# A change to a kernel

A Trainium2 kernel in Tile. Each change is traced through the code before it is run; then its result is given, and at the end why.

## The inputs

From the reference program:

~~~python
D_MODEL = 2048
BATCH = 1
SEQ = 512
DEPTH = 2
SSM_WIDTH = D_MODEL // 2
SSM_GROUP = 16
SSM_GROUPS = SSM_WIDTH // SSM_GROUP
SSM_STATE = 64
ATTN_WIDTH = D_MODEL - SSM_WIDTH
HEAD_DIM = 64
ATTN_HEADS = ATTN_WIDTH // (2 * HEAD_DIM)
MIX_WIDTH = SSM_WIDTH + ATTN_WIDTH
IN_WIDTH = 2 * SSM_WIDTH + 4 * ATTN_WIDTH
ROPE_THETA = 10000.0
Q_BLOCK = 128
NORM_EPS = 1e-6
DT_MIN = 1e-3
DT_MAX = 1e-1
kernel_name = "hybrid_s5_diffattn_adaln_trunk"
~~~

The reference program's inputs, by name, type and shape:

~~~text
x: float32 [1, 512, 2048]
c: float32 [1, 2048]
positions: int32 [1, 512]
norm_g: float32 [2, 2048]
w_ada: float32 [2, 2048, 6144]
b_ada: float32 [2, 6144]
w_in: float32 [2, 2048, 6144]
w_out: float32 [2, 2048, 2048]
ssm_a_re: float32 [2, 64, 64]
ssm_a_im: float32 [2, 64, 64]
ssm_b_re: float32 [2, 64, 64, 16]
ssm_b_im: float32 [2, 64, 64, 16]
ssm_c_re: float32 [2, 64, 16, 64]
ssm_c_im: float32 [2, 64, 16, 64]
ssm_d: float32 [2, 64, 16]
ssm_log_step: float32 [2, 64]
w_glu: float32 [2, 1024, 2048]
b_glu: float32 [2, 2048]
lam_q1: float32 [2, 64]
lam_k1: float32 [2, 64]
lam_q2: float32 [2, 64]
lam_k2: float32 [2, 64]
sub_g: float32 [2, 128]
final_g: float32 [2048]
~~~

## The kernel

This version passes the check below. Parts that the changes do not touch are left out, as marked.

~~~python
import math
from contextlib import ExitStack
import numpy as np
import concourse.bass as bass
import concourse.tile as tile
from concourse import mybir
from concourse._compat import with_exitstack
F32 = mybir.dt.float32
F32R = mybir.dt.float32r
BF16 = mybir.dt.bfloat16
I32 = mybir.dt.int32
AF = mybir.ActivationFunctionType
ALU = mybir.AluOpType
AX = mybir.AxisListType
DEPTH = 2
D = 2048
S = 512
P = 128
KT = D // P
NG = 64
EPS = 1e-6
NEG = -1.0e30
MAGIC = 12582912.0
PP_NG = 0
PP_BA = PP_NG + DEPTH * 16
PP_BG = PP_BA + DEPTH * 32
PP_SG = PP_BG + DEPTH * 16
PP_C = PP_SG + DEPTH
PP_ARE = PP_C + 16
PP_AIM = PP_ARE + DEPTH * NG
PP_W = PP_AIM + DEPTH * NG
CS_ID = 0
CS_MASK = CS_ID + P
CS_INVF = CS_MASK + P
CS_SG1 = CS_INVF + 1
CS_SG2 = CS_SG1 + 1
CS_SGR = CS_SG2 + 1
CS_TAP = CS_SGR + 1
CS_W = CS_TAP + P
UL = 32 + 16 + 48 + 16 + 32
NR = 2
NH = 4
SHARED = 8192
SIDE = 2560
WARM = 80
def idle(n):
    for _ in range(3 * n):
        yield
class Prog:
    def __init__(self, ctx, tc, io):
# ... lines 51 to 53 left out
        sp = ctx.enter_context(tc.tile_pool(name="sb", bufs=1))
        pp = ctx.enter_context(tc.tile_pool(name="ps", bufs=1, space=bass.MemoryType.PSUM))
        dp = ctx.enter_context(tc.tile_pool(name="dr", bufs=1, space=bass.MemoryType.DRAM))
        self.sp = sp
        self.hth = sp.tile([P, KT, S], F32R, name="hth")
        self.htl = sp.tile([P, KT, S], F32R, name="htl")
        self.hi = [sp.tile([P, 1024], F32R, name=f"hi{i}") for i in range(NH)]
        self.lo = [sp.tile([P, 1024], F32R, name=f"lo{i}") for i in range(NH)]
        self.TOT = 52992 - 2 * KT * S - 2 * NH * 1024 - SHARED - SIDE
        self.sb = sp.tile([P, self.TOT], F32, name="sb")
        self.top = 0
        self.bank = [pp.tile([P, 512], F32, name=f"bk{i}") for i in range(8)]
        self.sc = self.bank[5:7]
        self.uD = [dp.tile([1024, 512], F32, name=f"uD{i}") for i in range(DEPTH)]
        self.yD = [dp.tile([NG, P, 64], F32, name=f"yD{i}") for i in range(DEPTH)]
        self.kD = [dp.tile([112 + NG * 2048], F32, name=f"kD{i}") for i in range(DEPTH)]
        self.vD = [dp.tile([S, 1024], F32, name=f"vD{i}") for i in range(DEPTH)]
        self.yaD = [dp.tile([8, P, 512], F32, name=f"yaD{i}") for i in range(DEPTH)]
        self.xD = dp.tile([S, D], F32, name="xD")
        self.zD = [dp.tile([8, P, 512], F32, name=f"zD{i}") for i in range(DEPTH)]
        self.csD = dp.tile([2, 32, 512], F32, name="csD")
# ... lines 75 to 77 left out
        self.steps = 0
        self.raw = [self.alloc(1024) for _ in range(NR)]
        self.raw_at, self.raw_used = {}, {}
        self.n_dma = self.n_split = self.n_done = 0
        self.n_units = DEPTH * UL
    def alloc(self, n):
        a = self.top
        self.top += n
        assert self.top <= self.TOT, (self.top, self.TOT)
        return a
    def v(self, off, n):
        return self.sb[:, off:off + n]
    def shared(self, n, dt, name):
        return self.sp.tile([P, n], dt, name=name, tag="shared")
    def side(self, dt, name):
        self.sd = self.sp.tile([P, SIDE], dt, name=name, tag="side")
    def v2(self, off, n):
        return self.sd[:, off:off + n]
    def act(self, out, in_, func, **kw):
        self.nc.scalar.activation(out=out, in_=in_, func=func, **kw)
    def tt(self, out, a, b, op):
        self.nc.vector.tensor_tensor(out=out, in0=a, in1=b, op=op)
    def ts(self, out, a, s1, op0, s2=None, op1=None):
        if op1 is None:
            self.nc.vector.tensor_scalar(out=out, in0=a, scalar1=s1, scalar2=None, op0=op0)
        else:
            self.nc.vector.tensor_scalar(out=out, in0=a, scalar1=s1, scalar2=s2, op0=op0, op1=op1)
    def stt(self, out, a, s, b, op0, op1):
        self.nc.vector.scalar_tensor_tensor(out=out, in0=a, scalar=s, in1=b, op0=op0, op1=op1)
    def dma(self, out, in_):
        self.nc.gpsimd.dma_start(out=out, in_=in_)
    def mm(self, out, l, r, a, z):
        return self.nc.tensor.matmul(out, lhsT=l, rhs=r, start=a, stop=z)
    def mm3(self, ps, lh, ll, rh, rl, first, last):
        self.mm(ps, lh, rh, first, False)
        self.mm(ps, lh, rl, False, False)
        self.mm(ps, ll, rh, False, last)
    def tr(self, out, in_):
        return self.nc.tensor.transpose(out, in_, self.ident)
    def exp_acc(self, out, x, t, w):
        k, r, p = t
        M = ALU.mult
        A = ALU.add
# ... lines 121 to 137 left out
    def sincos(self, co, si, x, t):
        n, z, s, c, q = t
        M = ALU.mult
        A = ALU.add
# ... lines 142 to 171 left out
    def rsqrt(self, y, x, t):
        for _ in self.rsqrt_ops(y, x, t):
            pass
    def rsqrt_ops(self, y, x, t):
        M = ALU.mult
# ... lines 177 to 190 left out
    def cmul(self, orr, oi, ar, ai, br, bi, t):
        M = ALU.mult
        self.tt(orr, ar, br, M)
        self.tt(t, ai, bi, M)
        self.tt(orr, orr, t, ALU.subtract)
        yield from idle(1)
        self.tt(oi, ar, bi, M)
        self.tt(t, ai, br, M)
        self.tt(oi, oi, t, ALU.add)
    def step(self, pe=None, evac=None, units=1, first=False):
        self.steps += 1
        if first:
            self._evacs()
        due = [f for n, f in self.deferred if n <= self.steps]
# ... lines 205 to 217 left out
    def _evacs(self):
        evacs, self.evacs = self.evacs, []
        for f in evacs:
            f()
    def spawn(self, prio, g, early=False):
        if not early:
            next(g)
        self.bg.append((prio, g))
        self.bg.sort(key=lambda e: e[0])
    def busy(self, g):
        return any(e[1] is g for e in self.bg)
    def _phase(self):
        for e in list(self.bg):
            try:
                next(e[1])
            except StopIteration:
                self.bg.remove(e)
    def later(self, n, f):
        self.deferred.append((self.steps + n, f))
    def drain(self, g):
        while self.busy(g):
            self.step(units=0)
    def raw_of(self, u):
        return self.raw_at.get(u, self.raw[u % NR])
    def stream_ahead(self, most=99):
        nc = self.nc
        while True:
            moved = False
            u = self.n_dma
            if u < self.n_units and self.raw_used.get(self.raw_of(u), -1) < self.n_split:
                self.raw_used[self.raw_of(u)] = u
                nc.sync.dma_start(out=self.v(self.raw_of(u), 1024), in_=self.io["w"][u])
                self.n_dma += 1
                moved = True
            if most and self.n_split < self.n_dma and self.n_split < self.n_done + NH:
                most -= 1
                u = self.n_split
                raw = self.v(self.raw_of(u), 1024)
                h = self.hi[u % NH]
                self.act(h, raw, AF.Copy)
                self.tt(self.lo[u % NH], raw, h.bitcast(F32), ALU.subtract)
                self.n_split += 1
                moved = True
            if not moved:
                return
    def unit(self, u):
        assert self.n_done <= u < self.n_split, (self.n_done, u, self.n_split)
        return self.hi[u % NH], self.lo[u % NH]
class Names:
    pass
def build(ctx, tc, io):
    q = Prog(ctx, tc, io)
    nc = q.nc
    M, A, SUB = ALU.mult, ALU.add, ALU.subtract
    v = q.v
    bank = q.bank
    hth, htl = q.hth, q.htl
    cst = q.alloc(CS_W)
    par = q.alloc(PP_W)
    q.ident = v(cst + CS_ID, P)
    idm = v(q.alloc(128), 128).bitcast(BF16)
    idb, maskb = idm[:, 0:P], idm[:, P:]
    ones = v(q.alloc(P), P)
    cos_o, sin_o = q.alloc(512), q.alloc(512)
    COS, SIN = v(cos_o, 512), v(sin_o, 512)
    cs_o = q.alloc(16)
    mod_o = [(q.alloc(16), q.alloc(16)) for _ in range(DEPTH)]
    lam_o = q.alloc(DEPTH)
    sgl_o = q.alloc(DEPTH)
    bgh_o = q.alloc(DEPTH * 8)
    small_o = q.alloc(64)
    aRaw = [q.alloc(1024) for _ in range(2)]
    aAcc = q.alloc(512)
    R5 = q.alloc(4416)
    RA = q.top
    RAN = q.TOT - q.top
    v2 = q.v2
    def pc(col, n=1):
        return v(par + col, n)
    def cc(col, n=1):
        return v(cst + col, n)
    def layout(base, limit, **sizes):
        r = Names()
        o = base
        for name, (count, n) in sizes.items():
            got = []
            for _ in range(count):
                got.append(o)
                o += n
            setattr(r, name, got if count > 1 else got[0])
        assert o <= base + limit, (o - base, limit)
        return r
    ra = layout(RA, RAN, x=(2, 512), za=(2, 512), v=(1, 512), p0=(1, 768), p1=(1, 1024),
                wt0=(1, 384), wt1=(1, 512), of=(1, 512), sw=(1, 512), sm=(2, 32))
    ra.p, ra.wt = [ra.p0, ra.p1], [ra.wt0, ra.wt1]
    qa_o, kb_o, kl_o = [0, 512], [1024, 1536], 2048
    s5 = layout(R5, 4416, U=(2, 512), BE=(2, 384), K=(2, 128), D=(2, 128), PR=(1, 512),
                PI=(1, 512), GR=(1, 512), GI=(1, 512), A8=(1, 64))
    s5.g1, s5.g2 = s5.GR, s5.GI
    s5.run = (((v2, 0, 0, 7), (v2, 2048, 7, 1)), ((v, ra.of, 0, 7), (v2, 2192, 7, 1)))
    s5.A, s5.T = ra.p[0], ra.wt[0] - 128
    s5.tab = [RA + 2048 + 64 * i for i in range(24)]
    s5.tw = RA + 3584
    sh = layout(0, SHARED, X=(1, NG * 65), A=(1, 1024), B=(2, 1024))
    gl = layout(R5, 4416, gate=(1, D), g=(2, 512), zs=(2, 512))
    yst_o = [RA + 2048 + 512 * i for i in range(8)]
    no = layout(RA, RAN, xn=(3, D), ssq=(4, 8), t=(4, 4))
    no.hf, no.ot = [0, 512], [1024, 1536]
    ut_o = no.ot
    fg_o = no.xn[2]
    vst_o = [no.xn[0] + 512 * i for i in range(4)]
    ada_o = [RA, RA + 1024]
    nc.sync.dma_start(out=v(cst, CS_W), in_=io["cst"])
    nc.sync.dma_start(out=v(par, PP_W), in_=io["par"])
    xt = [q.shared(4 * D, F32, "x0")]
    q.side(F32, "sd0")
    def xv(st, c0=0, n=D):
        return xt[0][:, st * D + c0:st * D + c0 + n]
    x_in = io["x"]
    for st in range(4):
        nc.sync.dma_start(out=xv(st), in_=x_in[st * P:(st + 1) * P, :])
    nc.vector.memset(ones, 1.0)
    nc.vector.tensor_copy(out=idb, in_=cc(CS_ID, P))
    nc.vector.tensor_copy(out=maskb, in_=cc(CS_MASK, P))
    t16 = v(small_o, 16)
    q.act(t16, pc(PP_C, 16), AF.Tanh, scale=0.5)
    q.stt(v(cs_o, 16), t16, 1.0, pc(PP_C, 16), A, M)
    q.ts(v(cs_o, 16), v(cs_o, 16), 0.5, M)
    def setup_gen():
        yield from idle(6)
        tw = [v(RA + 128 * i, 128) for i in range(10)]
        posi = v(RA + 1280, 128).bitcast(I32)
        for b in range(4):
            q.dma(posi[b * 32:(b + 1) * 32, :], io["positions"][0, b * 128:(b + 1) * 128].partition_broadcast(32))
        lv = v(RA + 1408, DEPTH * 256)
        q.dma(lv, io["lam"].partition_broadcast(P))
        yield from idle(2)
        nc.vector.tensor_copy(out=tw[0], in_=posi)
        q.ts(tw[0], tw[0], cc(CS_INVF), M)
        yield from idle(1)
        yield from q.sincos(tw[6], tw[7], tw[0], tw[1:6])
        yield from idle(1)
        for b in range(4):
            for i, w in enumerate((tw[6], tw[7])):
                q.dma(q.csD[i, :, b * 128:(b + 1) * 128], w[b * 32:(b + 1) * 32, :])
        yield from idle(2)
        for b in range(4):
            for i, w in enumerate((COS, SIN)):
                q.dma(w[b * 32:(b + 1) * 32, :], q.csD[i])
        lv4 = lv.rearrange("p (l f d) -> p l f d", l=DEPTH, f=4)
        lp = v(RA + 128, DEPTH * 128)
        lp4 = lp.rearrange("p (l f d) -> p l f d", l=DEPTH, f=2)
        q.tt(lp4, lv4[:, :, 0:2, :], lv4[:, :, 2:4, :], M)
        ls = v(small_o + 16, 2 * DEPTH)
        nc.vector.tensor_reduce(out=ls, in_=lp.rearrange("p (a d) -> p a d", d=64), axis=AX.X, op=A)
        le = v(small_o + 20, 2 * DEPTH)
        yield from q.exp_acc(le, ls, [v(small_o + 24 + 4 * i, 4) for i in range(3)], 4)
        for l in range(DEPTH):
            li = 0.8 - 0.6 * math.exp(-0.3 * l)
            q.tt(v(lam_o + l, 1), v(small_o + 20 + 2 * l, 1), v(small_o + 21 + 2 * l, 1), SUB)
            q.ts(v(lam_o + l, 1), v(lam_o + l, 1), li, A, -1.0, M)
            q.ts(v(sgl_o + l, 1), pc(PP_SG + l), 0.5 * (1.0 - li), M)
            q.ts(v(bgh_o + 8 * l, 8), pc(PP_BG + 16 * l + 8, 8), 0.5, M)
        zz = v(RA + 1024, 112)
        nc.vector.memset(zz[0:1, :], 0.0)
        for l in range(DEPTH):
            q.dma(q.kD[l][0:112].unsqueeze(0), zz[0:1, :])
        yield from idle(2)
        q.ts(SIN, SIN, cc(CS_SGR), M)
    def ada_acc(raw, h, acc=None, first=False):
        for k in range(2):
            kk = 2 * h + k
            t = raw[:, 512 * k:512 * k + 512]
            a = v(aAcc, 512) if acc is None else acc[k]
            if kk == 0 or first:
                q.ts(a, t, v(cs_o + kk, 1), M)
            else:
                q.stt(a, t, v(cs_o + kk, 1), a, M, A)
    def ada_sum(c):
        b = bank[4]
        if c < 8:
            for k in range(4):
                q.mm(b[:, k:k + 1], v(aAcc + P * k, P), ones[:, 0:1], True, True)
        else:
            q.mm(b, ones, v(aAcc, 512), True, True)
    def ada_out(l, c):
        b = bank[4]
        if c < 8:
            k0 = 4 * (c % 4)
            f_o, s_o = mod_o[l]
            bb = pc(PP_BA + 32 * l + 16 * (c // 4) + k0, 4)
            if c < 4:
                q.tt(v(s_o + k0, 4), b[:, 0:4], bb, A)
            else:
                q.tt(v(f_o + k0, 4), b[:, 0:4], bb, A)
                q.stt(v(f_o + k0, 4), v(f_o + k0, 4), 1.0, pc(PP_NG + 16 * l + k0, 4), A, M)
        else:
            g0 = gl.gate + (c - 8) * 512
            q.tt(v(g0, 512), b, v(g0, 512), A)
    def ada_gen(l, chunks, ring, per, gate=False, late=0):
        units = [(c, h) for c in chunks for h in range(8)]
        def load(i):
            if i < len(units):
                c, h = units[i]
                nc.sync.dma_start(out=v(ring[i % len(ring)], 1024), in_=io["wada"][l, c, h])
        if gate:
            q.dma(v(gl.gate, D), io["bgate"][l].partition_broadcast(P))
        for i in range(len(ring)):
            load(i)
        yield
        yield
        yield
        def acc(i, n):
            for k in range(i, i + n):
                ada_acc(v(ring[k % len(ring)], 1024), units[k][1])
                load(k + len(ring))
        i = 0
        while i < len(units):
            c, h = units[i]
            n = per if isinstance(per, int) else per[i // 8]
# ... lines 438 to 447 left out
            if h + n == 8:
                if i == len(units):
                    yield from idle(late)
                yield
# ... lines 452 to 458 left out
    def norm_ops(st, ncol):
        y, xx, t = (v(no.t[i] + st, 1) for i in range(3))
        nc.vector.tensor_reduce(out=xx, in_=v(no.ssq[st], ncol), axis=AX.X, op=A)
        yield
        q.ts(xx, xx, 1.0 / D, M, EPS, A)
        yield
        yield from q.rsqrt_ops(y, xx, t)
    def norm_stats(st, ncol):
        for _ in norm_ops(st, ncol):
            pass
        return v(no.t[0] + st, 1)
    woven = [iter(())]
    def hb_norm(st):
        q.act(v(no.xn[st % 3], D), xv(st), AF.Copy, scale=v(no.t[0] + st, 1))
    TB = (7, 0, 1, 4)
    def hb_trans(xn, tb):
        for kb in range(4):
            for k in range(4):
                q.tr(bank[tb[kb]][:, k * P:(k + 1) * P], xn[:, (4 * kb + k) * P:(4 * kb + k + 1) * P])
    def hb_scale(l, kbs=range(4)):
        f_o, s_o = mod_o[l]
        for kb in kbs:
            for k in range(4):
                kk = 4 * kb + k
                t, x = v2(512 * kb + k * P, P), bank[TB[kb]][:, k * P:(k + 1) * P]
                if kb % 2 == 0:
                    q.act(t, x, AF.Identity, scale=v(f_o + kk, 1), bias=v(s_o + kk, 1))
                else:
                    q.ts(t, x, v(f_o + kk, 1), M, v(s_o + kk, 1), A)
                    next(woven[0], 0)
    def hb_split(st, kbs=(0, 2, 1, 3)):
        for kb in kbs:
            dh = hth[:, 4 * kb:4 * kb + 4, st * P:(st + 1) * P]
            dl = htl[:, 4 * kb:4 * kb + 4, st * P:(st + 1) * P]
            hf3 = v2(512 * kb, 512).rearrange("p (k s) -> p k s", k=4)
            q.act(dh, hf3, AF.Copy)
            q.tt(dl, hf3, dh.bitcast(F32), SUB)
            next(woven[0], 0)
    S5 = [Names() for _ in range(DEPTH)]
    for o in S5:
        o.d = o.u = o.r = o.v = 0
        o.done = o.read = False
    def s5_load_be(l, j, lo):
        q.dma(v(s5.BE[j % 2], 384), io["be"][l, j, :, lo:lo + 384])
    def s5_load_u(l, j):
        src = q.uD[l][j * P:(j + 1) * P, :].rearrange("(g q) (s c) -> (q s) g c", q=16, c=64)
        q.dma(v(s5.U[j % 2], 512).rearrange("p (g c) -> p g c", c=64), src)
    def tab3(o):
        return v(o, 512).rearrange("p (g t) -> p g t", t=8)
    def s5_prep(l):
        T = [v(x, 64) for x in s5.tab]
        are, aim = pc(PP_ARE + NG * l, NG), pc(PP_AIM + NG * l, NG)
        lst, step, xr, th, er, co, si = T[0:7]
        q.dma(lst, io["lstep"][l].partition_broadcast(P))
# ... lines 513 to 521 left out
        PR, PI, GR, GI, TW = (tab3(x) for x in (s5.PR, s5.PI, s5.GR, s5.GI, s5.tw))
# ... lines 523 to 528 left out
        q.tt(den, den, t0, A)
        nc.vector.reciprocal(out=den, in_=den)
        yield from idle(1)
        q.tt(fr, nr, are, M)
# ... lines 533 to 539 left out
        yield from idle(1)
        nc.vector.tensor_copy(out=PR[:, :, 0], in_=a1r)
        nc.vector.tensor_copy(out=PI[:, :, 0], in_=a1i)
        for n in (1, 2, 4):
            ar = PR[:, :, n - 1].unsqueeze(2).to_broadcast([P, NG, n])
            ai = PI[:, :, n - 1].unsqueeze(2).to_broadcast([P, NG, n])
            yield from q.cmul(PR[:, :, n:2 * n], PI[:, :, n:2 * n], ar, ai, PR[:, :, 0:n], PI[:, :, 0:n], TW[:, :, 0:n])
            yield from idle(1)
        nc.vector.tensor_copy(out=GR[:, :, 0], in_=fr)
        nc.vector.tensor_copy(out=GI[:, :, 0], in_=fi)
        frb = fr.unsqueeze(2).to_broadcast([P, NG, 7])
        fib = fi.unsqueeze(2).to_broadcast([P, NG, 7])
# ... lines 552 to 555 left out
    def s5_gen(l):
        o = S5[l]
        GR, GI = tab3(s5.GR), tab3(s5.GI)
        s5_load_be(l, 0, 0)
        q.dma(v(s5.D[0], 128), io["ssm_d"][l, 0:P].partition_broadcast(P))
        yield from idle(1)
        nc.vector.memset(o.X[:, :, 0], 0.0)
        yield from idle(1)
        IC = [[None] * 8 for _ in range(2)]
        for i in range(2):
            for f, a, g0, n in s5.run[i]:
                t = f(a, 144 * n).rearrange("p (g e) -> p g e", e=144)
                q.act(t[:, :, 0:P], q.ident.unsqueeze(1).to_broadcast([P, n, P]), AF.Copy)
                for g in range(n):
                    IC[i][g0 + g] = t[:, g]
        yield from idle(1)
        def place(g):
            return (q.sc + [bank[4]])[g // 3], (P if g >= 6 else 0) + (g % 3) * 144
        def wide(b):
            n = 3 if b < 2 else 2
            o0 = P if b == 2 else 0
            return (q.sc + [bank[4]])[b][:, o0:o0 + 144 * n].rearrange("p (g e) -> p g e", e=144)
        def built(j):
            kk = v(s5.K[j % 2], 128)
# ... lines 580 to 588 left out
            for b in range(3):
                w3 = wide(b)
                g0, n = 3 * b, w3.shape[1]
                q.act(o.B[j % 2][:, P * g0:P * (g0 + n)].rearrange("p (g e) -> p g e", e=P), w3[:, :, 0:P], AF.Copy)
            o.r = j + 1
        for j in range(8):
# ... lines 595 to 599 left out
            R = o.A[j % 2]
# ... lines 601 to 619 left out
            for g in range(8):
                b, c0 = place(g)
                q.mm(b[:, c0:c0 + 144], R[:, g * P:(g + 1) * P], IC[j % 2][g], True, True)
            yield
        while o.v < 6:
# ... lines 625 to 629 left out
    def s5_state_gen(l):
        o = S5[l]
        todo = got = 0
        while o.v < 8:
            yield
            if todo > o.v:
                j = o.v
                q.act(o.X[:, 8 * j:8 * j + 8, 1:65], bank[3].rearrange("p (g c) -> p g c", c=64), AF.Copy)
                o.v = j + 1
            if got < 8 and o.d > got and o.v >= got - 1:
                s5_load_u(l, got)
                got += 1
                def there(n=got):
                    o.u = n
# ... lines 644 to 646 left out
            if j < 8 and o.u > j and o.r > j:
                U = v(s5.U[j % 2], 512)
                for g in range(8):
                    q.mm(bank[3][:, g * 64:(g + 1) * 64], o.B[j % 2][:, g * P:(g + 1) * P],
                         U[:, g * 64:(g + 1) * 64], True, True)
                todo = j + 1
            yield
        X = o.X
        PR, PI = tab3(s5.PR), tab3(s5.PI)
# ... lines 656 to 668 left out
        def load_m(j):
            base = q.kD[l][16384 * j:16384 * (j + 1)]
            src = bass.AP(base.tensor, base.offset, [[16, P], [2048, 8], [1, P]])
            q.dma(o.B[j % 2].rearrange("p (g f) -> p g f", g=8), src)
# ... lines 673 to 676 left out
        def gelu(j):
            b = bank[3 - j % 2]
            g1, g2 = v(s5.g1, 512), v(s5.g2, 512)
            q.act(g1, b, AF.Square)
            q.act(g1, g1, AF.Copy, scale=0.044715, bias=1.0)
            q.tt(g1, g1, b, M)
            q.act(g1, g1, AF.Tanh, scale=math.sqrt(2.0 / math.pi))
            q.stt(g2, g1, 1.0, b, A, M)
            dst = q.yD[l][8 * j:8 * j + 8].rearrange("g r c -> r g c")
            q.dma(dst, g2.rearrange("p (g c) -> p g c", c=64))
        for j in range(8):
# ... lines 688 to 692 left out
            O = o.A[j % 2]
# ... lines 694 to 707 left out
            U = v(s5.U[j % 2], 512)
            for g in range(8):
                q.mm(b[:, g * 64:(g + 1) * 64], Mb[:, g], U[:, g * 64:(g + 1) * 64], True, False)
                q.mm(b[:, g * 64:(g + 1) * 64], O[:, g * P:(g + 1) * P], X[:, 8 * j + g, 0:64], False, True)
            yield
        o.read = True
        yield
        gelu(7)
        o.done = True
        yield
        yield
    def attn_gen(l, h):
        n = h % 2
        V, Z = v(ra.v, 512), v(ra.za[n], 512)
        KL = v2(kl_o, 512)
        OF = v(ra.of, 512)
# ... lines 724 to 728 left out
        def pt(i):
            return v(ra.p[i % 2], 1024 if i % 2 else 768).rearrange("p (m k) -> p m k", m=2)
        def scores(i):
            N = (i + 1) * P
            assert S5[l].r == 8
            for m in range(2):
                qa, r = v2(qa_o[m] + i * P, P), slice(64 * m, 64 * m + 64)
                q.mm(q.sc[m][:, 0:N], qa, v2(kb_o[m], N), True, False)
                q.mm(q.sc[m][:, 0:N], qa[r], KL[r, 0:N], False, False)
                q.mm(q.sc[m][:, i * P:N], idb, maskb, False, True)
        def softmax(i):
            N = (i + 1) * P
            assert S5[l].read
            for m in range(2):
                nc.vector.tensor_reduce(out=nmx[:, m:m + 1], in_=q.sc[m][:, 0:N], axis=AX.X, op=ALU.max)
            q.ts(nmx, nmx, -0.125, M)
            for m in range(2):
                q.act(pt(i)[:, m, 0:N], q.sc[m][:, 0:N], AF.Exp, scale=0.125, bias=nmx[:, m:m + 1],
                      accum_out=ssum[:, 2 * i + m:2 * i + m + 1])
        def mix(i):
            N = (i + 1) * P
            nc.vector.reciprocal(out=ngc, in_=s1[:, i, 1:2])
            q.stt(ngc, s1[:, i, 0:1], v(lam_o + l, 1), ngc, M, M)
            q.stt(pt(i)[:, 0, 0:N], pt(i)[:, 1, 0:N], ngc, pt(i)[:, 0, 0:N], M, A)
        def turn(i):
            for j in range(i + 1):
                q.tr(bank[7][:, j * P:(j + 1) * P], pt(i)[:, 0, j * P:(j + 1) * P])
        def turned(i):
            assert S5[l].done
            N = (i + 1) * P
            q.act(v(ra.wt[i % 2], N), bank[7][:, 0:N], AF.Copy)
        def values(i):
            assert S5[l].done
            b = bank[2][:, i * P:(i + 1) * P]
            for j in range(i + 1):
                q.mm(b, v(ra.wt[i % 2] + j * P, P), V[:, j * P:(j + 1) * P], j == 0, j == i)
        def valued(i):
            oi = OF[:, i * P:(i + 1) * P]
            q.act(oi, bank[2][:, i * P:(i + 1) * P], AF.Copy)
            q.act(v(ra.wt[i % 2], P), oi, AF.Square, accum_out=ssq[:, i:i + 1])
        for t in range(10):
            if t == 1:
                q.dma(V.rearrange("p (j e) -> p j e", j=4),
                      q.vD[l][:, h * P:(h + 1) * P].rearrange("(j p) e -> p j e", p=P))
            if 0 <= t - 2 < 4:
                mix(t - 2)
            if t == 8:
                nc.vector.reciprocal(out=t_a, in_=s1[:, :, 0])
                q.tt(t_b, t_a, t_a, M)
                q.tt(t_b, t_b, ssq, M)
                q.ts(t_b, t_b, 1.0 / P, M, EPS, A)
                q.rsqrt(t_c, t_b, ssq)
                q.tt(t_c, t_c, t_a, M)
                for i in range(4):
                    q.act(OF[:, i * P:(i + 1) * P], OF[:, i * P:(i + 1) * P], AF.Copy, scale=t_c[:, i:i + 1])
            yield
            for lag, f in ((3, turned), (4, valued), (1, softmax)):
                if 0 <= t - lag < 4:
                    f(t - lag)
            if t == 9:
                q.stt(Z, bank[2], v(sgl_o + l, 1), Z, M, M)
                q.dma(q.yaD[l][h], Z)
            yield
            for lag, f in ((0, scores), (3, values), (2, turn)):
                if 0 <= t - lag < 4:
                    f(t - lag)
            if t == 8:
                for i in range(4):
                    q.tr(bank[2][:, i * P:(i + 1) * P], OF[:, i * P:(i + 1) * P])
            yield
    ring = [v(a, 1024) for a in aRaw + [R5, R5 + 1024, RA, RA + 1024, RA + 4096, RA + 5120]] + [v2(no.ot[0], 1024)]
    order = [(c, h) for c in range(8) for h in range(8)]
    acc2 = ((v(aAcc, 512), v2(2048, 512)), (COS, SIN))
    PEH = {c: (3, 6) if c % 2 else (3,) for c in range(8)}
    PEH[0] = tuple(range(8))
    FB = (2, 3, 5, 6)
    FU = (7, 0)
    def first_load(i):
        if i < len(order):
            c, h = order[i]
            nc.sync.dma_start(out=ring[i % len(ring)], in_=io["wada"][0, c, h])
    row_o = no.hf[0]
    def first_out(c):
        f_o, s_o = mod_o[0]
        for o, b0, c0 in ((f_o, 16, 0), (s_o, 0, 2)):
            d = v(o + 2 * c, 2)
            q.tt(d, bank[4][:, 4 * c + c0:4 * c + c0 + 2], pc(PP_BA + b0 + 2 * c, 2), A)
        d = v(f_o + 2 * c, 2)
        q.stt(d, d, 1.0, pc(PP_NG + 2 * c, 2), A, M)
    def first_mod(k):
        f_o, s_o = mod_o[0]
        x = xT[:, :, k, :]
        t = v2(no.hf[k % 2], 512)
        hi, lo = hth[:, k], htl[:, k]
        f, sft = v(f_o + k, 1), v(s_o + k, 1)
        q.act(t.rearrange("p (s c) -> p s c", s=4), x, AF.Identity, scale=f, bias=sft)
        q.act(hi, t, AF.Copy)
        q.tt(lo, t, hi.bitcast(F32), SUB)
    def first_rows(c):
        wh, wl = q.unit(3 * (c // 2) + 2 * (c % 2))
        for st in range(4):
            for k in range(2):
                kk = 2 * c + k
                q.mm3(bank[FB[st]], hth[:, kk, st * P:(st + 1) * P], htl[:, kk, st * P:(st + 1) * P],
                      wh[:, k * 512:(k + 1) * 512], wl[:, k * 512:(k + 1) * 512], kk == 0, kk == KT - 1)
        q.n_done += 1 - c % 2
    def first_ucols(c, a):
        wh, wl = q.unit(3 * (c // 2) + 1)
        for k in range(2):
            kk = 2 * c + k
            c0 = (kk % 4) * 256 + a * P
            q.mm3(bank[FU[a]], wh[:, c0:c0 + P], wl[:, c0:c0 + P], hth[:, kk], htl[:, kk], kk == 0, kk == KT - 1)
        if a == 1:
            q.n_done += 2 * (c % 2)
    def first_part(i):
        c, h = order[i]
        r = ring[i % len(ring)]
        if h in PEH[c]:
            for a in range(2):
                q.mm(bank[1][0:1, :], v(cs_o + 2 * h + a, 1), r[:, 512 * a:512 * a + 512], h == PEH[c][0] and a == 0, len(PEH[c]) == 8 and h == 7 and a == 1)
        else:
            ada_acc(r, h, acc2[c % 2], h == min(set(range(8)) - set(PEH[c])))
        first_load(i + len(ring))
    def first_sum(c):
        for a in range(2 if len(PEH[c]) < 8 else 0):
            q.mm(bank[1][0:1, :], ones[:, 0:1], acc2[c % 2][a], False, a == 1)
    def first_turn(c):
        row = v2(row_o, 512)[0:1, :]
        q.act(row, bank[1][0:1, :], AF.Copy)
        for k in range(4):
            q.mm(bank[4][:, 4 * c + k:4 * c + k + 1], row[:, P * k:P * k + P], ones[0:1, 0:1], True, True)
    for i in range(len(ring)):
        first_load(i)
    q.stream_ahead(0)
    prep = s5_prep(0)
    def more_prep(n):
        for _ in range(3 * n):
            next(prep, 0)
    for i in range(WARM):
        q.mm(bank[1][:, 0:256], idb, idm, True, True)
    more_prep(10)
    for st in range(4):
        q.act(hth[:, 4 * st:4 * st + 4].rearrange("p k s -> p (k s)"), xv(st), AF.Square, accum_out=v(no.ssq[st], 1))
    y4, x4, t4 = (v(no.t[i], 4) for i in range(3))
    q.ts(x4, v(no.ssq[0], 32).rearrange("p (s c) -> p s c", c=8)[:, :, 0], 1.0 / D, M, EPS, A)
    q.rsqrt(y4, x4, t4)
    xT = xt[0].rearrange("p (s k c) -> p s k c", s=4, k=KT)
    def x_norm(st):
        q.act(xv(st), xv(st), AF.Copy, scale=y4[:, st:st + 1])
    todo = []
    at = [0]
    def parts(n):
        for _ in range(n):
            i = at[0]
            if i == len(order):
                return
            c, h = order[i]
            at[0] += 1
            if i % 16 in (9, 10) or i > 16 and i % 16 == 1:
                q.stream_ahead(1)
            if todo and h == 4:
                todo.pop(0)()
            first_part(i)
            if h == 7:
                first_sum(c)
    parts(4)
    x_norm(0)
    for st in range(4):
        tb = ((0, 2, 3, 5), (6, 7, 0, 2))[st % 2]
        if st < 3:
            x_norm(st + 1)
        hb_trans(xv(st), tb)
        for kb in range(4):
            q.act(xv(st, 512 * kb, 512), bank[tb[kb]], AF.Copy)
        parts(1)
    more_prep(99)
    for c in range(8):
        parts(8 * c + 8 - at[0])
        if todo:
            todo.pop(0)()
        parts(2)
        if c == 7:
            q.stream_ahead(1)
        first_turn(c)
        if todo:
            todo.pop(0)()
        first_out(c)
        for k in (2 * c, 2 * c + 1):
            first_mod(k)
        todo += [lambda c=c: first_rows(c), lambda c=c: first_ucols(c, 0), lambda c=c: first_ucols(c, 1)]
    while todo:
        todo.pop(0)()
    rot = [0]
    def next_bank():
        rot[0] += 1
        return bank[rot[0] % 2]
    vn = [0]
    def layer(l):
        u0 = l * UL
        last = l == DEPTH - 1
        o = S5[l]
        def rows3(b, st, wh, wl, kks, w, first, fin):
            for k, kk in enumerate(kks):
                q.mm3(b, hth[:, kk, st * P:(st + 1) * P], htl[:, kk, st * P:(st + 1) * P],
                      wh[:, k * w:(k + 1) * w], wl[:, k * w:(k + 1) * w],
                      first and k == 0, fin and k == len(kks) - 1)
        def v_out(b, st, cb):
            t = v2(ut_o[vn[0] % 2], 256)
            vn[0] += 1
            q.act(t, b, AF.Copy)
            q.dma(q.vD[l][st * P:(st + 1) * P, cb * 256:(cb + 1) * 256], t)
        VB = (2, 7, 0, 1, 5, 6) if l == 0 else (0, 1, 2, 7, 5, 6)
        def v_bank(st, cb):
            i = 4 * (cb - (2 if l == 0 else 1)) + st
            assert i < 4 or o.r == 8
            return bank[VB[i % 6]][:, 0:256]
        def v_step(un, cb, kc):
            def pe():
                wh, wl = q.unit(un)
                for st in (2, 3, 1, 0) if l > 0 and cb == 1 and kc == 0 else range(4):
                    rows3(v_bank(st, cb), st, wh, wl, range(4 * kc, 4 * kc + 4), 256, kc == 0, kc == 3)
            def evac():
                for st in range(4):
                    v_out(v_bank(st, cb), st, cb)
            q.step(pe, evac if kc == 3 else None)
        def u_out(j, b):
            ut = v2(ut_o[j % 2], 512)
            q.act(ut.rearrange("p (s c) -> p s c", s=8),
                  b.rearrange("p (c s) -> p s c", s=8)[:, ::-1, :], AF.Copy)
            q.dma(q.uD[l][j * P:(j + 1) * P, :], ut)
            def there():
                o.d = j + 1
            q.later(2, there)
        def start_s5():
            t = q.shared(SHARED, F32, f"ss{l}")
            o.X = t[:, sh.X:sh.X + NG * 65].rearrange("p (g c) -> p g c", c=65)
            o.A = [t[:, sh.A:sh.A + 1024], v(s5.A, 1024)]
            o.T = v(s5.T, 1024)
            o.B = [t[:, b:b + 1024] for b in sh.B]
            o.gen = s5_gen(l)
            o.sgen = s5_state_gen(l)
            q.spawn(1, o.gen, True)
            q.spawn(2, o.sgen, True)
        start_s5()
        phase = Names()
        phase.out = False
        def ada_chain():
            if not last:
                yield from ada_gen(l + 1, (4, 5), aRaw, 1)
            while not o.done:
                yield from idle(1)
            yield from ada_gen(l, (8, 9, 10, 11), aRaw, 1, True)
            if not last:
                yield from ada_gen(l + 1, (0, 1), aRaw, 1)
                while not phase.out:
                    yield from idle(1)
                yield from ada_gen(l + 1, (2, 3, 6, 7), aRaw + ada_o, 2)
        if l == 0:
            q.spawn(5, setup_gen(), True)
        rest = ada_chain()
        q.spawn(3, rest, True)
        def col_units(un, b, lh, ll, kn=KT, evac=None):
            nu = kn // 8
            for hf in range(nu):
                def pe():
                    wh, wl = q.unit(un + hf)
                    for k in range(8):
                        kk = 8 * hf + k
                        q.mm3(b, wh[:, k * P:(k + 1) * P], wl[:, k * P:(k + 1) * P], lh[:, kk], ll[:, kk],
                              kk == 0, kk == kn - 1)
                q.step(pe, evac if hf == nu - 1 else None)
            return un + nu
        if l == 0:
            def first_out():
                for st in range(4):
                    t = v(vst_o[st], 512)
                    q.act(t, bank[FB[st]], AF.Copy)
                    q.dma(q.vD[0][st * P:(st + 1) * P, 0:512], t)
            q.evacs += [lambda: u_out(0, bank[FU[0]]), lambda: u_out(1, bank[FU[1]]), first_out]
# ... lines 1008 to 1019 left out
            def z_out(j=j, b=b):
                zs = v(ra.za[j % 2], 512)
                q.act(zs, b, AF.Tanh, scale=0.5)
                q.stt(zs, zs, 1.0, b, A, M)
                q.dma(q.zD[l][j], zs)
            un = col_units(un, b, hth, htl, evac=z_out)
        def rope(kind):
            x, sw = v(ra.x[kind], 512), v(ra.sw, 512)
            q.tt(x, x, COS, M)
            q.tt(sw, sw, SIN, M)
            q.tt(x, x, sw, A)
        def qk_split(kind):
            x = v(ra.x[kind], 512)
            for m in range(2):
                r, far = slice(64 * m, 64 * m + 64), slice(64 - 64 * m, 128 - 64 * m)
                if kind == 0:
                    kb = v2(kb_o[m], 512)
                    q.act(kb[r], x[r], AF.Copy)
                    q.act(kb[far], x[r], AF.Copy)
                    q.tt(v2(kl_o, 512)[r], x[r], kb[r].bitcast(F32), SUB)
                else:
                    qa = v2(qa_o[m], 512)
                    q.act(qa[r], x[r], AF.Copy)
                    q.tt(qa[far], x[r], qa[r].bitcast(F32), SUB)
        def glu_gen(hgth, hgtl):
            y4 = q.yD[l].rearrange("g (s e) c -> g s e c", e=16)
            stage = gl.g + gl.zs
            def load(j):
                for e in range(2):
                    nc.sync.dma_start(
                        out=v(stage[j % 4], 512)[64 * e:64 * e + 64, :].rearrange("p (s c) -> p s c", c=64),
                        in_=y4[:, :, 2 * j + e, :])
# ... lines 1052 to 1054 left out
            for j in range(8):
                g = v(stage[j % 4], 512)
                q.act(hgth[:, j], g, AF.Copy, scale=0.5)
                q.stt(hgtl[:, j], g, 0.5, hgth[:, j].bitcast(F32), M, SUB)
                if j < 4:
# ... lines 1060 to 1062 left out
        for h in range(8):
            if h == 6:
                assert o.done and not q.busy(o.gen) and not q.busy(o.sgen)
                gt = q.shared(8192, F32R, f"gt{l}").rearrange("p (a k s) -> p a k s", a=2, k=8)
                hgth, hgtl = gt[:, 0], gt[:, 1]
                gg = glu_gen(hgth, hgtl)
                q.spawn(4, gg, True)
            for kind in range(3):
                b = next_bank()
                def qk_out(b=b, kind=kind):
                    x, sw = v(ra.x[kind], 512), v(ra.sw, 512)
                    q.act(x, b, AF.Copy)
                    for a in range(4):
                        nc.sync.dma_start(out=sw[a * 32:(a + 1) * 32, :], in_=x[(a ^ 1) * 32:((a ^ 1) + 1) * 32, :])
                    q.later(2 - kind, lambda: rope(kind))
                    q.later(3 - kind, lambda: qk_split(kind))
                def za_out(b=b, h=h):
                    z = v(ra.za[h % 2], 512)
                    q.act(z, b, AF.Tanh, scale=0.5)
                    q.stt(z, z, 1.0, b, A, M)
                    q.spawn(0, attn_gen(l, h))
# ... lines 1084 to 1086 left out
        def next_of_3():
            turns[0] += 1
            return bank[(0, 1, 3)[turns[0] % 3]]
        def z_load(j):
            q.dma(v(gl.zs[j % 2], 512), q.zD[l][j])
        def ys_split(j):
            t = v(gl.g[j % 2], 512)
            q.act(hth[:, j], t, AF.Copy, scale=0.25)
            q.stt(htl[:, j], t, 0.25, hth[:, j].bitcast(F32), M, SUB)
        def ya_load():
            for k in range(8):
                nc.sync.dma_start(out=v(yst_o[k], 512), in_=q.yaD[l][k])
        def ya_split(k):
            t = v(yst_o[k], 512)
            q.act(hth[:, 8 + k], t, AF.Copy)
            q.tt(htl[:, 8 + k], t, hth[:, 8 + k].bitcast(F32), SUB)
        z_load(0)
        z_load(1)
        for j in range(8):
# ... lines 1106 to 1111 left out
            def a_out(j=j, ysr=ysr, zs=zs, ba=ba):
                q.stt(ysr, ba.rearrange("p (s c) -> p c s", s=8), pc(PP_BG + 16 * l + j),
                      zs.rearrange("p (c s) -> p c s", s=8), A, M)
            def b_out(j=j, ysr=ysr, th=zs, bb=bb):
                q.act(th, bb, AF.Tanh, scale=0.5, bias=v(bgh_o + 8 * l + j, 1))
                q.stt(ysr, th.rearrange("p (s c) -> p c s", s=8), 1.0, ysr, A, M)
                ys_split(j)
                if j < 6:
                    z_load(j + 2)
# ... lines 1121 to 1124 left out
            if j >= 6:
                q.evacs.append(lambda j=j: [ya_split(k) for k in range(4 * (j - 6) + 2, 4 * (j - 6) + 4)])
        phase.out = True
        q.side(F32, f"sd{l + 1}")
        if not last:
            def later_prep():
                yield from idle(2)
                yield from s5_prep(l + 1)
            prep = later_prep()
            q.spawn(4, prep, True)
        xt[0] = q.shared(4 * D, F32, f"x{l + 1}")
        xs = x_in if l == 0 else q.xD
        for st in range(4):
            nc.gpsimd.dma_start(out=xv(st), in_=xs[st * P:(st + 1) * P, :])
        def out_evac(b, st, cb, c0, w):
            t = v2(no.ot[st % 2] if cb < 4 else 2048 + 256 * (st % 2), w)
            x = xv(st, c0, w)
            q.tt(t, b, v(gl.gate + c0, w), M)
            q.tt(x, x, t, A)
            q.act(t, x, AF.Square, accum_out=v(no.ssq[st] + cb, 1))
        for cb in range(4):
            w = 512 if cb < 3 else 256
            c0 = 512 * cb
            bs = [bank[i][:, 0:w] for i in ((0, 1, 2, 3), (5, 6, 7, 0), (1, 2, 3, 5), (6, 7, 0, 1))[cb]]
            nu = 8 if cb < 3 else 4
            kp = 16 // nu
            for hh in range(nu):
                def pe():
                    wh, wl = q.unit(un)
                    for st in range(4):
                        rows3(bs[st], st, wh, wl, range(hh * kp, (hh + 1) * kp), w, hh == 0, hh == nu - 1)
                def evac(bs=bs, cb=cb, c0=c0, w=w):
                    for st in range(4):
                        out_evac(bs[st], st, cb, c0, w)
                q.step(pe, evac if hh == nu - 1 else None, first=cb > 0 and hh == 0)
                un += 1
        assert not q.busy(rest) and (last or not q.busy(prep))
        if not last:
            q.raw_at = {un + 6: aRaw[0], un + 7: aRaw[1]}
        c0 = 1792
        LB = (2, 3, 5, 6)
        if last:
            q.dma(v(fg_o, D), io["final_g"].partition_broadcast(P))
        def last_cols(st, hh):
            wh, wl = q.unit(un + hh)
            rows3(bank[LB[st]][:, 0:256], st, wh, wl, range(4 * hh, 4 * hh + 4), 256, hh == 0, hh == 3)
        def row_out(st):
            out_evac(bank[LB[st]][:, 0:256], st, 4, c0, 256)
            if not last:
                nc.gpsimd.dma_start(out=q.xD[st * P:(st + 1) * P, :], in_=xv(st))
        def row_norm(st):
            norm_stats(st, 5)
            hb_norm(st)
        def row_fin(st):
            row_out(st)
            y = norm_stats(st, 5)
            xn = v(no.xn[st % 2], D)
            q.stt(xn, xv(st), y, v(fg_o, D), M, M)
            nc.sync.dma_start(out=io["out"][st * P:(st + 1) * P, :], in_=xn)
        def cols(st):
            q.step(lambda: [last_cols(st, hh) for hh in range(4)], units=0)
        def turn_rows(st):
            q.step(lambda: hb_trans(v(no.xn[st % 3], D), TB), units=0)
        if last:
            for st in range(3):
# ... lines 1190 to 1212 left out
        if last:
            q.step(units=0)
            return
        u1 = u0 + UL
        def v_rows(st, hh):
            wh, wl = q.unit(u1 + hh)
            rows3(bank[LB[st]][:, 0:256], st, wh, wl, range(4 * hh, 4 * hh + 4), 256, hh == 0, hh == 3)
        def v_rows_out(st):
            t = v2(2048 + 256 * (st % 2), 256)
            q.act(t, bank[LB[st]][:, 0:256], AF.Copy)
            q.dma(q.vD[l + 1][st * P:(st + 1) * P, 0:256], t)
        q.evacs += [lambda: [None for _ in woven[0]], lambda: hb_norm(2), lambda: row_out(3),
# ... lines 1225 to 1238 left out
def trunk(ctx: ExitStack, tc: tile.TileContext, io):
    with tc.manual_schedule():
        build(ctx, tc, io)
def _layout(x, c, positions, norm_g, w_ada, b_ada, w_in, w_out, ssm_a_re, ssm_a_im, ssm_b_re, ssm_b_im,
# ... lines 1243 to 1248 left out
    def put_cols(u, m):
        for h in range(m.shape[0] // 1024):
            w[u + h] = m[h * 1024:(h + 1) * 1024].reshape(8, P, P).transpose(1, 0, 2).reshape(P, 1024)
        return u + m.shape[0] // 1024
    for l in range(DEPTH):
        u = l * UL
# ... lines 1255 to 1257 left out
        def put_v(u, cb):
            m = wv[:, :, 256 * cb:256 * (cb + 1)].reshape(4, 4, P, 256)
            w[u:u + 4] = m.transpose(0, 2, 1, 3).reshape(4, P, 1024)
            return u + 4
        if l == 0:
            wu = wi[:, 0:256].reshape(KT, P, 256)
# ... lines 1264 to 1305 left out
    def pk(a):
        return a.reshape(-1, P).T
    par = np.empty((P, PP_W), f)
    par[:, PP_NG:PP_BA] = pk(norm_g)
    par[:, PP_BA:PP_BG] = pk(np.ascontiguousarray(b_ada[:, 0:2 * D]))
    par[:, PP_BG:PP_SG] = pk(b_glu)
    par[:, PP_SG:PP_C] = pk(sub_g)
# ... lines 1313 to 1326 left out
    cst[:, CS_SGR] = np.where(r % 64 < 32, -1.0, 1.0)
    return dict(
        x=np.ascontiguousarray(x[0]), positions=np.ascontiguousarray(positions), w=w,
        wada=wada.reshape(DEPTH, 12, 8, P, 1024), be=be.reshape(DEPTH, 8, P, 512), par=par, cst=cst,
# ... lines 1331 to 1334 left out
def kernel(**inputs):
# ... lines 1336 to 1341 left out
    for name, a in arrays.items():
        a = np.ascontiguousarray(a)
        feed[f"in_{name}"] = a
        io[name] = nc.dram_tensor(f"in_{name}", a.shape, mybir.dt.from_np(a.dtype), kind="ExternalInput").ap()
    io["out"] = nc.dram_tensor("out_0", (S, D), F32, kind="ExternalOutput").ap()
# ... lines 1347 to 1351 left out
~~~

## The check

Each version is built for the chip and then run in the instruction-level simulator with its race detector on. The run must end, and the outputs must be finite and agree with the reference within bounds. A version can fail by a data race, a semaphore race, a deadlock, NaN or inf, wrong values, a read of memory that it has not written, or a refusal by the build. The simulator fills memory that was never written with NaN and refuses most reads of bytes that still belong to an earlier tile. Tile gives a tile its slot at its first write; tiles of one tag take their slots in the order in which the code first writes them, while other ready work may be reordered; a deadlock over slots is found when the kernel is built. The race detector takes semaphore waits and drains, with what follows from them, as order. Queue order serves between TensorE's matmuls and transposes, except in the row-tile case below; on another engine it does not order a compute instruction's write after an earlier compute instruction's read, whatever the distance. It also counts as data races, when nothing orders them, two engines on one PSUM bank and 32-partition quadrant, reads included; two matmuls from different row tiles of one tiling mode into one bank and quadrant; and two Pool instructions in which different Q7 cores both read or both write the same 16 partitions, the cores being counted from each operand's start partition. A wait on an engine's compute instruction covers its earlier compute instructions. Most reads of SBUF or PSUM bytes last written under another tensor's name are refused, padding included.

## Change 1, to the kernel above

~~~diff
--- before.py
+++ after.py
@@ -337,6 +337,8 @@
     for st in range(4):
         nc.sync.dma_start(out=xv(st), in_=x_in[st * P:(st + 1) * P, :])
     nc.vector.memset(ones, 1.0)
+    zero = v(q.alloc(4), 4)
+    nc.vector.memset(zero, 0.0)
     nc.vector.tensor_copy(out=idb, in_=cc(CS_ID, P))
     nc.vector.tensor_copy(out=maskb, in_=cc(CS_MASK, P))
     t16 = v(small_o, 16)
@@ -807,12 +809,18 @@
         if i < len(order):
             c, h = order[i]
             nc.sync.dma_start(out=ring[i % len(ring)], in_=io["wada"][0, c, h])
-    row_o = no.hf[0]
+    def first_bank(c):
+        return bank[(1, 4)[c % 2]]
+    def first_cols(c, t, rhs, first, fin):
+        if first:
+            q.mm(first_bank(c)[:, 0:4], idb, zero.bitcast(BF16)[:, 0:4], True, False)
+        for k in range(4):
+            q.mm(first_bank(c)[:, k:k + 1], t[:, P * k:P * k + P], rhs, False, fin and k == 3)
     def first_out(c):
         f_o, s_o = mod_o[0]
         for o, b0, c0 in ((f_o, 16, 0), (s_o, 0, 2)):
             d = v(o + 2 * c, 2)
-            q.tt(d, bank[4][:, 4 * c + c0:4 * c + c0 + 2], pc(PP_BA + b0 + 2 * c, 2), A)
+            q.tt(d, first_bank(c)[:, c0:c0 + 2], pc(PP_BA + b0 + 2 * c, 2), A)
         d = v(f_o + 2 * c, 2)
         q.stt(d, d, 1.0, pc(PP_NG + 2 * c, 2), A, M)
     def first_mod(k):
@@ -845,18 +853,14 @@
         r = ring[i % len(ring)]
         if h in PEH[c]:
             for a in range(2):
-                q.mm(bank[1][0:1, :], v(cs_o + 2 * h + a, 1), r[:, 512 * a:512 * a + 512], h == PEH[c][0] and a == 0, len(PEH[c]) == 8 and h == 7 and a == 1)
+                first_cols(c, r[:, 512 * a:512 * a + 512], v(cs_o + 2 * h + a, 1),
+                           h == PEH[c][0] and a == 0, len(PEH[c]) == 8 and h == 7 and a == 1)
         else:
             ada_acc(r, h, acc2[c % 2], h == min(set(range(8)) - set(PEH[c])))
         first_load(i + len(ring))
     def first_sum(c):
         for a in range(2 if len(PEH[c]) < 8 else 0):
-            q.mm(bank[1][0:1, :], ones[:, 0:1], acc2[c % 2][a], False, a == 1)
-    def first_turn(c):
-        row = v2(row_o, 512)[0:1, :]
-        q.act(row, bank[1][0:1, :], AF.Copy)
-        for k in range(4):
-            q.mm(bank[4][:, 4 * c + k:4 * c + k + 1], row[:, P * k:P * k + P], ones[0:1, 0:1], True, True)
+            first_cols(c, acc2[c % 2][a], ones[:, 0:1], False, a == 1)
     for i in range(len(ring)):
         first_load(i)
     q.stream_ahead(0)
@@ -909,7 +913,6 @@
         parts(2)
         if c == 7:
             q.stream_ahead(1)
-        first_turn(c)
         if todo:
             todo.pop(0)()
         first_out(c)
~~~

### Trace

1. The hunks in order.
 - Hunk 1: `zero = v(q.alloc(4), 4)` and a memset to 0.0. It touches `sb` and `q.top`.
 - Hunk 2: `row_o` goes. `first_bank(c)` gives bank 1 for even c and bank 4 for odd c. `first_cols` adds one bf16 matmul into columns 0:4, then four matmuls of one column each. `first_out` reads columns `c0:c0 + 2` of that bank.
 - Hunk 3: `first_part` and `first_sum` call `first_cols`. `first_turn` goes, with its ScalarE copy through `v2(row_o, 512)` and its four matmuls into bank 4.
 - Hunk 4: the call of `first_turn(c)` goes.

2. Is the column arithmetic equal to the old? The old row was `sum_p cs[p] * r[p, j]` for j in 0..511, and column k of bank 4 took `row[P*k:P*k+P]`. The new matmul has `lhsT = t[:, P*k:P*k+P]` and `rhs` of shape [128, 1], so output partition m of column k is `sum_p t[p, 128k+m] * rhs[p]`. That is the same number. `first_sum` with `ones[:, 0:1]` follows the same form. `first_out` drops the 4c offset because each chunk now starts at column 0. The indices agree.

3. Does accumulation hold with four columns open in one bank? The Trainium skill's PSUM page says a `first_mm` matmul clears the bits of the whole bank over the written quadrants, and that a matmul without it adds where the bit is set. The opening matmul `q.mm(first_bank(c)[:, 0:4], idb, zero.bitcast(BF16)[:, 0:4], True, False)` has the flag and sets columns 0..3. All later ones pass `False`, so no column clears another. Each column then holds the opening value plus its products. This is right only if the opening value is 0, that is, if `zero` holds zeros when TensorE reads it.

4. When does the opening matmul run for each chunk?
 - c=0: `PEH[0]` is 0..7, so it opens at i=0 (h=0, a=0), inside `parts(4)`.
 - c=1: `PEH[1]` is (3, 6), so it opens at i=11.
 - c=2: (3,), so i=19.
 - c=7: i=59.
 For c≥1, `first_sum` comes after h=7 and ends the chunk. Each chunk gets exactly one opening.

5. Are banks 1 and 4 free of others during this phase? The transposes use `((0, 2, 3, 5), (6, 7, 0, 2))`, `FB` is (2, 3, 5, 6) and `FU` is (7, 0). Before `first_out(c)`, `parts(2)` runs items h=0 and 1 of c+1. For c=0 those are items 8 and 9, neither in `PEH[1]`, so they go through `ada_acc` and touch no PSUM. Chunk c+1 also has the other bank. Bank 1 is opened again at i=19, after `first_out(0)` has been traced, and Tile's tracking of the bank gives the wait. The removal of the `v2(row_o, 512)` write takes no wait that another printed user needs; `first_mod` writes and reads `no.hf[k % 2]` itself.

6. Are the operands legal? `zero` is 4 fp32, 8 bf16 after the bitcast, and 4 are taken; `idb` is bf16 [128, 128]. The output is 4 fp32 columns in one bank. The fp32 column matmul has the form that `ada_sum` uses. Nothing here is refused by a printed rule.

7. Where does `zero` lie? `R5 = q.alloc(4416)` is followed by `RA = q.top` and `RAN = q.TOT - q.top`. Between there and hunk 1 only `layout(...)` calls run, and `layout` adds up offsets without touching `q.top`. So when `q.alloc(4)` runs, `q.top` is still RA, and `zero` is `sb[:, RA:RA+4]`. The assert in `alloc` passes, since `top` becomes RA+4, below TOT. The layouts `ra` and `no` start at RA as well, so the four words belong to the scratch region too.

8. Who writes RA..RA+3 between the memset and i=0? The ring is `aRaw + [R5, R5 + 1024, RA, RA + 1024, ...]`. `aRaw` has two entries, so ring[4] is `v(RA, 1024)`. The loop `for i in range(len(ring)): first_load(i)` runs for i = 0..8 before `parts(4)`. At i=4 it issues `nc.sync.dma_start(out=ring[4], in_=io["wada"][0, 0, 4])`. Those 1024 words cover all of `zero`. Tile sees the overlap in `sb` and orders the DMA after the memset, and the matmul of i=0 after the DMA. Hence there is no race: on every schedule the matmul reads the first four words' bytes of a weight unit.

9. Could a later line restore the zeros before a later chunk? There is one memset only. Ring[4] is reloaded by `first_load(i + len(ring))` after i=4, 13, 22 and so on, each time with weights. At i=11 the slot holds unit 13; at i=19, unit 22. Every chunk opens on weight bits.

10. What value results? `zero.bitcast(BF16)[:, 0:4]` is the low and high halves of the first two fp32 weights in each partition. The high halves are the weights roughly, which already makes the modulation wrong. The low halves are mantissa bits read as bf16: sign, eight exponent bits, seven more. Any exponent from 0 to 255 can come up, so magnitudes reach 1e38, and about one in 256 is inf or NaN. One opening has 128 × 2 = 256 low halves, so about one such value is expected per chunk, and there are eight chunks. An identity matmul multiplies it by zeros for the other outputs, so one NaN or inf in a column spreads NaN over the other 127 partitions of that column.

11. How does it travel? `first_out` adds bank columns into `mod_o[0]`, and `first_mod` uses these as scale and bias for `hth` and `htl`. The row products then carry NaN into everything. Even without an exact NaN, scales near 1e38 overflow in fp32. `_layout` is partly left out, so the weights' low bits are not shown; if they were all zero the result would be only finite wrong values.

12. Forecast. The column rewrite and the banks hold; the certain fault is `zero` sharing RA with ring[4], overwritten by the load of unit 4 before its first use. It is ordered, written memory of the same tensor, so neither a race nor an unwritten read is met. Weight bits read as bf16 seed the sums, and NaN or inf should appear first; finite wrong values come second.

Verdict before the run: it produces NaN or inf (chance of passing: 3 in 100).

### Result

The version produced NaN or inf.

~~~text
NonfiniteError: sb_75 has 2 nan elements, 0.390625%
~~~

## Trying a fix

Steps 7 to 10 found it: `zero` shares RA with ring[4]. The message's 2 NaNs at 0.390625% make 512 elements, exactly `zero.bitcast(BF16)[:, 0:4]` over 128 partitions of `sb`. The four words must be allocated before `RA = q.top`.

~~~diff
--- before.py
+++ after.py
@@ -290,4 +290,5 @@
     aAcc = q.alloc(512)
     R5 = q.alloc(4416)
+    zero = v(q.alloc(4), 4)
     RA = q.top
     RAN = q.TOT - q.top
@@ -338,5 +339,4 @@
         nc.sync.dma_start(out=xv(st), in_=x_in[st * P:(st + 1) * P, :])
     nc.vector.memset(ones, 1.0)
-    zero = v(q.alloc(4), 4)
     nc.vector.memset(zero, 0.0)
     nc.vector.tensor_copy(out=idb, in_=cc(CS_ID, P))
~~~

RA now starts four words above `zero`, so no ring slot or layout covers it and every chunk opens on zeros. RAN shrinks by 4: the printed allocations leave 6402 words, and the largest layout, `ra`, takes 6336, unless a left-out line allocates more. Banks 1 and 4 alternate cleanly, and only the opening matmul clears bits. The remaining risk is a fault in the column sums that the NaN hid, which looks small. Chance of passing: 90 in 100.

The patched version passed the check.

The pass confirms that `zero`, allocated ahead of `RA = q.top`, stays zero for the openings; the version was not run on a chip. The patch cures the fault, adds no order and keeps the column sums, giving up four words of RAN. "the largest layout, `ra`, takes 6336" holds only over RA: `sh` takes 7232, inside SHARED. No printed line shows another allocation after RA.

## Why change 1 failed

The deciding rule comes from the code: the first words allocated after `RA = q.top` lie inside the scratch laid out from RA, since `layout` never moves `q.top`. The earlier kernel had no such constant. A chip would load the same weights over it and seed layer 0's sums with them (not run). The PSUM page's rule, that matmuls without `first_mm` add where the bit is set, keeps that seed.

The trace in hindsight. The forecast was right. Step 7 decided it by placing `zero` at RA, and step 8 by finding ring[4] over it and unit 4 loaded before item 0. Recounted: `ring` has 9 entries; the openings for c=0, 1, 2 and 7 fall at items 0, 11, 19 and 59; slot 4 then holds units 4, 13, 22 and 58. Two details were wrong, and neither changes the forecast. Step 8 says that the matmul reads the first four words; the four bf16 it takes are the first two words, as step 10 has it. Step 7 says that only `layout(...)` calls run before hunk 1; loads, `q.shared` and `q.side` run there too, and none of them moves `q.top`.

The result settles the doubt left in step 11: the weights' low bits are not all zero, since bf16 NaNs turned up. The patched version keeps the columns and banks of steps 2 to 5, so those hold in the simulator. The run showed no second fault.

To carry over. When a change adds a constant from a bump allocator, check whether the call comes after a scratch base was taken from the same top. Then list every buffer laid out from that base that is written between the constant's memset and its last read.
